# A change to a kernel

A Trainium2 kernel in Tile. Each change is traced through the code before it is run; then its result is given, and at the end why.

## The inputs

From the reference program:

~~~python
D_MODEL = 1024
BATCH = 1
SEQ = 512
DEPTH = 1
POOL_GROUPS = 4
POOL_WINDOWS = (2, 4, 8, 16)
POOL_WIDTH = D_MODEL // 2
POOL_GROUP_DIM = POOL_WIDTH // POOL_GROUPS
N_HEADS = 8
QK_NOPE_DIM = 128
QK_ROPE_DIM = 64
V_DIM = 128
Q_LORA = D_MODEL // 4
KV_LORA = D_MODEL // 8
QK_DIM = QK_NOPE_DIM + QK_ROPE_DIM
ROPE_THETA = 10000.0
Q_BLOCK = 128
D_FF = 4 * D_MODEL
EPS = 1e-6
IN_COLS = POOL_WIDTH + Q_LORA + KV_LORA + QK_ROPE_DIM + 2 * D_MODEL
SPLITS = tuple(np.cumsum([POOL_WIDTH, Q_LORA, KV_LORA, QK_ROPE_DIM, D_MODEL]).tolist())
kernel_name = "hybrid_pool_mla_gated_block"
_drawn_inputs = setup_inputs
def setup_inputs(seed: int = 0) -> dict:
    key = jax.random.key(seed)
    ks = jax.random.split(key, 24)
    L, D = DEPTH, D_MODEL
    def w(k, shape, fan_in):
        return jax.random.normal(k, shape, jnp.float32) * fan_in ** -0.5
    def gain(k, shape):
        return 1.0 + 0.01 * jax.random.normal(k, shape, jnp.float32)
    x = jax.random.normal(ks[0], (BATCH, SEQ, D), jnp.float32)
    offsets = jax.random.randint(ks[1], (BATCH, 1), 0, 1024, jnp.int32)
    positions = (jnp.arange(SEQ, dtype=jnp.int32)[None, :] + offsets).astype(jnp.int32)
    return {
        "x": x,
        "positions": positions,
        "g_mix": gain(ks[2], (L, D)),
        "w_in": w(ks[3], (L, D, IN_COLS), D),
        "b_gate": 0.01 * jax.random.normal(ks[4], (L, 2 * D), jnp.float32),
        "pool_w": w(ks[5], (L, POOL_GROUPS, POOL_GROUP_DIM, POOL_GROUP_DIM), POOL_GROUP_DIM),
        "pool_scale": gain(ks[6], (L, POOL_WIDTH)),
        "w_pool_proj": w(ks[7], (L, POOL_WIDTH, D), POOL_WIDTH),
        "g_q": gain(ks[8], (L, Q_LORA)),
        "w_uq": w(ks[9], (L, Q_LORA, N_HEADS * QK_DIM), Q_LORA),
        "g_kv": gain(ks[10], (L, KV_LORA)),
        "w_ukv": w(ks[11], (L, KV_LORA, N_HEADS * (QK_NOPE_DIM + V_DIM)), KV_LORA),
        "w_attn_proj": w(ks[12], (L, N_HEADS * V_DIM, D), N_HEADS * V_DIM),
        "w_out": w(ks[13], (L, D, D), D),
        "g_mlp": gain(ks[14], (L, D)),
        "w_mlp_in": w(ks[15], (L, D, D_FF), D),
        "w_mlp_out": w(ks[16], (L, D_FF, D), D_FF),
        "g_final": gain(ks[17], (D,)),
    }
def setup_inputs(seed=0):
    import zlib
    import numpy as np
    out = dict(_drawn_inputs(seed))
    spreads = {}
    factors = {'g_mix': 8.0,
     'b_gate': 37.645,
     'pool_scale': 39.856,
     'g_q': 41.95,
     'g_kv': 44.45,
     'g_mlp': 40.453,
     'g_final': 32.812}
    for name, (base, spread) in spreads.items():
        noise = np.random.default_rng([zlib.crc32(name.encode()), seed]).standard_normal(out[name].shape)
        drawn = base * np.exp(spread * noise) if base else spread * noise
        out[name] = __import__('jax').numpy.asarray(drawn.astype(out[name].dtype))
    for name, factor in factors.items():
        out[name] = (out[name] * factor).astype(out[name].dtype)
    return out
~~~

## The kernel

This version passes the check below. Parts that the changes do not touch are left out, as marked.

~~~python
import math
from contextlib import ExitStack
import numpy as np
import concourse.bass as bass
import concourse.tile as tile
from concourse import mybir
from concourse._compat import with_exitstack
from concourse.masks import make_identity, make_causal_mask
F32 = mybir.dt.float32
F32R = mybir.dt.float32r
I32 = mybir.dt.int32
AF = mybir.ActivationFunctionType
# ... lines 13 to 15 left out
P = 128
S = 512
D = 1024
NT = S // P
KD = D // P
# ... lines 21 to 24 left out
QL = 256
KVL = 128
PW = 512
WINDOWS = (2, 4, 8, 16)
FF = 4096
EPS = 1e-6
SCALE = 1.0 / math.sqrt(DN + DR)
C_Q = PW
C_GA = PW + QL + KVL + DR
C_GB = C_GA + D
# ... lines 35 to 41 stand in the diff
                 w_out, g_mlp, w_mlp_in, w_mlp_out, g_final, inv_freq, inv_count, out):
    nc = tc.nc
    def pool(stack, name, bufs=1, space=None, side=None):
        kw = {} if space is None else {"space": space}
        if side is not None:
            kw["side"] = side
        return stack.enter_context(tc.tile_pool(name=name, bufs=bufs, reuse_waits="tile", **kw))
    def f32(ap):
        return ap.bitcast(F32)
    def split(src, hi, lo, lo_eng=None):
        nc.scalar.copy(hi, src)
        (lo_eng or nc.vector).tensor_tensor(out=lo, in0=src, in1=f32(hi), op=ALU.subtract)
    def mm3(acc, whi, wlo, ahi, alo, first, last):
        nc.tensor.matmul(acc, whi, ahi, start=first, stop=False)
        nc.tensor.matmul(acc, whi, alo, start=False, stop=False)
        nc.tensor.matmul(acc, wlo, ahi, start=False, stop=last)
    const = pool(ctx, "const")
    wp = pool(ctx, "wp")
    small = pool(ctx, "small", bufs=4)
    spill = ctx.enter_context(tc.tile_pool(name="spill", bufs=1, space=bass.MemoryType.DRAM))
    ident = const.tile([P, P], F32, name="ident")
    mask = const.tile([P, P], F32, name="mask")
    neghalf = const.tile([P, 2], F32, name="neghalf")
    vec = const.tile([P, 20], F32, name="vec")
    bg, psc = vec[:, :2 * KD], vec[:, 2 * KD:]
    def rstd_of(ms, n, tag):
        v = small.tile([P, n], F32, name=tag + "v", tag=tag + "v")
        nc.vector.tensor_scalar_add(v, ms, EPS)
        r = small.tile([P, n], F32, name=tag + "r", tag=tag + "r")
        nc.gpsimd.tensor_tensor(out=r, in0=v, in1=neghalf[:, :n], op=ALU.pow)
        return r
    nchunk = [0]
# ... lines 74 to 80 stand in the diff
            nc.sync.dma_start(view(raw), src)
        if parts:
            return raw, hi, lo
        split(raw[:, :cols], hi[:, :cols], lo[:, :cols])
        return hi, lo
    def chunk(src, a, b, own=None):
        v = lambda t: t[:, :a * b].rearrange("p (a b) -> p a b", a=a)
        hi, lo = load_chunk([(v, src)], a * b, own=own)
        return v(hi), v(lo)
    w_in_v = w_in.rearrange("(k p) c -> p k c", p=P)
    x_v = x.rearrange("(t p) d -> t p d", p=P)
    def proj_t(acc, w, a_hi, a_lo, k0, k1, kn):
        whi, wlo = w
        for k in range(k0, k1):
            mm3(acc, whi[:, k, :], wlo[:, k, :], a_hi[:, k, :], a_lo[:, k, :], k == 0, k == kn - 1)
    def norm_rows(xt, t, g_bc, tmp, tag):
        junk = tmp.tile([P, D], F32, name=f"{tag}junk{t}", tag="junk", bufs=1)
        ms = small.tile([P, 1], F32, name=f"{tag}ms{t}", tag=tag + "ms")
        nc.scalar.activation(junk, xt, AF.Square, scale=1.0 / math.sqrt(D), accum_out=ms)
        r = rstd_of(ms, 1, tag)
        h = tmp.tile([P, D], F32, name=f"{tag}h{t}", tag="hrow")
        for c in range(2):
            cs = slice(c * 512, (c + 1) * 512)
            nc.vector.scalar_tensor_tensor(out=h[:, cs], in0=xt[:, cs], scalar=r, in1=g_bc[:, cs],
                                           op0=ALU.mult, op1=ALU.mult)
        return h
    def transpose_rows(h, t, hi, lo, psT, tag):
        for half in range(2):
            pt = psT.tile([P, 4, P], F32, name=f"{tag}pt{t}_{half}", tag="T")
            for j in range(4):
                k = half * 4 + j
                nc.tensor.transpose(pt[:, j, :], h[:, k * P:(k + 1) * P], ident)
            dst = (slice(None), slice(half * 4, half * 4 + 4), slice(t * P, (t + 1) * P))
            split(pt, hi[dst], lo[dst])
# ... lines 115 to 127 left out
    qr = lat.tile([P, NT, NH * DR], F32, name="qr")
# ... lines 129 to 131 left out
    NG = FF // P // FFG
    HALF = FFG // 2
    QB = {"11": (0, 0), "12": (1, 0), "21": (0, 1), "22": (1, 1)}
    def block(q, name):
        kh, fh = QB[name]
        c = (q * FFG + fh * HALF) * P
        return w1_v[:, kh * 4:kh * 4 + 4, c:c + HALF * P]
    IN_DRAM = [(q, n) for q in range(NG) for n in ((1, 3, 2, 4) if q == 0 else (1, 3))]
    sums = {(q, n): spill.tile([P, 4, HALF * P], F32, name=f"S{n}_{q}") for q, n in IN_DRAM}
    def sum_copies():
        for q, n in IN_DRAM:
            nc.scalar.dma_start(sums[q, n], block(q, {1: "21", 3: "11", 2: "11", 4: "12"}[n]))
            yield
    def sum_adds():
        for q, n in IN_DRAM:
            src = block(q, "22") if n == 1 else block(q, "21") if n == 3 else sums[q, 1 if n == 2 else 2]
            nc.gpsimd.dma_start(sums[q, n], src, accum_op=ALU.add)
            yield
    copies, adds = sum_copies(), sum_adds()
    psT = pool(early, "psT", bufs=2, space=bass.MemoryType.PSUM)
    psM = pool(early, "psM", bufs=4, space=bass.MemoryType.PSUM)
    psS = pool(early, "psS", bufs=2, space=bass.MemoryType.PSUM)
    vs, qs, hs, vw, ww = {}, {}, {}, {}, {}
    def project_w(h):
        if h % 2 == 0:
# ... lines 157 to 160 left out
            split(vr.rearrange("p a b -> p (a b)"), vwh, vwl)
# ... lines 162 to 167 left out
        split(wr, wh, wl)
        ww[h] = wh, wl
    def project(h):
        if h % 2 == 0:
            vwh, vwl = vw.pop(h)
            v_hi = pj.tile([P, NT, 2 * DV], F32R, name=f"vhi{h}", tag="vhi")
            v_lo = pj.tile([P, NT, 2 * DV], F32R, name=f"vlo{h}", tag="vlo")
            for t2 in range(2):
                ps = psM.tile([P, 2, 2 * DV], F32, name=f"vps{h}_{t2}", tag="mm")
                for j in range(2):
                    tok = slice((2 * t2 + j) * P, (2 * t2 + j + 1) * P)
                    a = ps[:, j, :]
                    nc.tensor.matmul(a, ckv_hi[:, tok], vwh, start=True, stop=False)
                    nc.tensor.matmul(a, ckv_hi[:, tok], vwl, start=False, stop=False)
                    nc.tensor.matmul(a, ckv_lo[:, tok], vwh, start=False, stop=True)
                ts2 = slice(2 * t2, 2 * t2 + 2)
                split(ps, v_hi[:, ts2, :], v_lo[:, ts2, :])
            pt = psT.tile([P, S], F32, name=f"qrt{h}", tag="T")
            for t in range(NT):
                nc.tensor.transpose(pt[:, t * P:(t + 1) * P], qr[:, t, h * DR:(h + 2) * DR], ident)
            for j in range(2):
                q2 = pj.tile([P, S], F32R, name=f"qst{h + j}", tag=f"qst{j}")
                mine, other = slice(j * DR, (j + 1) * DR), slice((1 - j) * DR, (2 - j) * DR)
                nc.scalar.copy(q2[mine], pt[mine])
                nc.vector.tensor_tensor(out=q2[other], in0=pt[mine], in1=f32(q2[mine]), op=ALU.subtract)
                qs[h + j] = q2
                vs[h + j] = v_hi, v_lo
        wh, wl = ww.pop(h)
# ... lines 196 to 199 left out
        ps = psM.tile([P, S], F32, name=f"qps{h}", tag="mm")
        proj_t(ps, (wh, wl), cq_hi, cq_lo, 0, 2, 2)
        nc.scalar.mul(q_hi, ps, SCALE)
        nc.vector.scalar_tensor_tensor(out=q_lo, in0=ps, scalar=SCALE, in1=f32(q_hi),
                                       op0=ALU.mult, op1=ALU.subtract)
        ps = psM.tile([P, S], F32, name=f"kps{h}", tag="mm")
        mm3(ps, wh[:, 2, :], wl[:, 2, :], ckv_hi, ckv_lo, True, True)
        split(ps, k_hi, k_lo)
        hs[h] = q_hi, q_lo, k_hi, k_lo
    with ExitStack() as pre:
# ... lines 210 to 217 left out
        pos_i = tb.tile([P, NT], I32, name="pos_i")
        frq = tb.tile([P, 32], F32, name="frq")
        xs = [tmp.tile([P, D], F32, name=f"x{t}", tag="xt", bufs=4) for t in range(NT)]
        g_bc = tmp.tile([P, D], F32, name="g_bc", tag="g_bc", bufs=1)
# ... lines 222 to 230 left out
        lraw = [load_chunk([(lv, w_in_v[:, 2 * c:2 * c + 2, C_Q:C_Q + LAT])], 2 * LAT, True) for c in range(4)]
        lw = [(lv(hi), lv(lo)) for _, hi, lo in lraw]
# ... lines 233 to 246 left out
        ck, sk, cq, sq = (tb.tile([P, NT, 2, 32], F32, name=n) for n in ("ck", "sk", "cq", "sq"))
        def rotary_tables():
            pos_f = tb.tile([P, NT], F32, name="pos_f")
            nc.vector.tensor_copy(pos_f, pos_i)
            ang = tb.tile([P, NT, 32], F32, name="ang")
            for t in range(NT):
                nc.vector.tensor_scalar_mul(ang[:, t, :], frq, pos_f[:, t:t + 1])
            yield
            kk = tb.tile([P, NT, 32], F32, name="kk")
            magic = 12582912.0
            two_pi = 2.0 * math.pi
            def parts(c, bits):
                got, rest = [], c
                for b in bits:
                    q = 2.0 ** (math.floor(math.log2(abs(rest))) - b + 1)
                    piece = math.floor(rest / q) * q
                    got.append(piece)
                    rest -= piece
                return got + [float(np.float32(rest))]
            for period, bits in ((4096.0 * two_pi, (7, 7, 7)), (two_pi, (8, 12))):
                nc.vector.tensor_scalar(out=kk, in0=ang, scalar1=1.0 / period, scalar2=magic,
                                        op0=ALU.mult, op1=ALU.add)
                nc.vector.tensor_scalar_add(kk, kk, -magic)
                yield
                for n, piece in enumerate(parts(period, bits)):
                    nc.vector.scalar_tensor_tensor(out=ang, in0=kk, scalar=-piece, in1=ang,
                                                   op0=ALU.mult, op1=ALU.add)
                    if n % 2:
                        yield
# ... lines 276 to 278 left out
            neg_abs = tb.tile([P, NT, 32], F32, name="neg_abs")
            nc.vector.scalar_tensor_tensor(out=neg_abs, in0=ang, scalar=-1.0, in1=ang,
                                           op0=ALU.mult, op1=ALU.min)
            yield
            nc.scalar.activation(ck[:, :, 0, :], neg_abs, AF.Sin, bias=hpi)
            nc.scalar.activation(sk[:, :, 1, :], ang, AF.Sin)
            yield
# ... lines 286 to 291 left out
        def latents_mm(t, ks, passes):
            if t not in lat_ps:
                lat_ps[t] = psM.tile([P, 512], F32, name=f"lat{t}", tag="mm"), []
            ps, done = lat_ps[t]
            tok = slice(t * P, (t + 1) * P)
            for k in ks:
                whi, wlo = lw[k // 2]
                for p in passes:
                    h, w = ((h_hi, whi), (h_lo, whi), (h_hi, wlo))[p]
                    done.append(p)
                    nc.tensor.matmul(ps[:, :LAT], h[:, k, tok], w[:, k % 2, :], start=len(done) == 1,
                                     stop=len(done) == 3 * KD)
        def latents_end(t):
            ps = lat_ps.pop(t)[0]
# ... lines 306 to 313 left out
            for a, b, n in ((0, QL, 0), (QL, QL + KVL, 1)):
                nc.vector.scalar_tensor_tensor(out=rf[:, a:b], in0=ps[:, a:b], scalar=r[:, n:n + 1],
                                               in1=gl_bc[:, a:b], op0=ALU.mult, op1=ALU.mult)
# ... lines 317 to 326 left out
        def latents_t(t):
            tok = slice(t * P, (t + 1) * P)
            pt = psS.tile([P, 4, P], F32, name=f"lpt{t}", tag="S")
            for j in range(4):
                nc.tensor.transpose(pt[:, j, :], rows[t][:, j, :], ident)
            split(pt[:, 0:2, :], cq_hi[:, :, tok], cq_lo[:, :, tok])
            split(pt[:, 2, :], ckv_hi[:, tok], ckv_lo[:, tok])
            split(pt[:, 3, :], kr_hi[:, tok], kr_lo[:, tok])
        def square(t):
            junk = tmp.tile([P, D], F32, name=f"n1junk{t}", tag="junk", bufs=1)
            ms = small.tile([P, 1], F32, name=f"n1ms{t}", tag="n1ms")
            nc.scalar.activation(junk, xs[t], AF.Square, scale=1.0 / math.sqrt(D), accum_out=ms)
            return rstd_of(ms, 1, "n1")
        def scale_rows(t, r):
            h = tmp.tile([P, D], F32, name=f"n1h{t}", tag="hrow")
            for c in range(2):
                cs = slice(c * 512, (c + 1) * 512)
                nc.vector.scalar_tensor_tensor(out=h[:, cs], in0=xs[t][:, cs], scalar=r, in1=g_bc[:, cs],
                                               op0=ALU.mult, op1=ALU.mult)
            return h
        def lat_hi(c):
            raw, hi, _ = lraw[c]
            nc.scalar.copy(hi[:, :2 * LAT], raw[:, :2 * LAT])
        def lat_lo(c, eng):
            raw, hi, lo = (t[:, :2 * LAT] for t in lraw[c])
            eng.tensor_tensor(out=lo, in0=raw, in1=f32(hi), op=ALU.subtract)
        def load_u(g):
            W["u", g] = chunk(w_in_v[:, :, g * P:(g + 1) * P], KD, P)
        def pool_in(g):
            ps = psM.tile([P, S], F32, name=f"u{g}", tag="mm")
            whi, wlo = W.pop(("u", g))
            for n, (w, a) in enumerate(((whi, h_hi), (whi, h_lo), (wlo, h_hi))):
# ... lines 359 to 361 left out
            nc.scalar.copy(u, ps)
            cur, step = u, 1
            while step < WINDOWS[g]:
                nxt = tmp2.tile([P, S], F32, name=f"win{g}_{step}", tag="win", bufs=3)
                nc.gpsimd.tensor_copy(nxt[:, :step], cur[:, :step])
                nc.gpsimd.tensor_tensor(out=nxt[:, step:], in0=cur[:, step:], in1=cur[:, :S - step], op=ALU.add)
# ... lines 368 to 391 left out
        def q_rotary(t):
            whi, wlo = qw[0]
            tok = slice(t * P, (t + 1) * P)
            ps = psS.tile([P, 512], F32, name=f"qrps{t}", tag="S")
# ... lines 396 to 418 left out
            ps = psM.tile([P, S], F32, name=f"ga{d}", tag="mm")
# ... lines 420 to 423 left out
        def pool_proj(d):
            c = slice(d % 2 * P, (d % 2 + 1) * P)
            pa = psM.tile([P, S], F32, name=f"pa{d}", tag="mm")
# ... lines 427 to 437 left out
        for _ in range(NWARM):
            nc.tensor.matmul(warm, wz[:, :P], wz, start=True, stop=True)
        rot = rotary_tables()
        C = [(2 * c, 2 * c + 1) for c in range(4)]
        HH, LH, HL = (0,), (1,), (2,)
        next(rot)
        r0 = square(0)
        next(rot)
        h0 = scale_rows(0, r0)
        r1 = square(1)
        next(rot)
        transpose_rows(h0, 0, h_hi, h_lo, psT, "n1")
        next(rot)
        lat_hi(0)
        latents_mm(0, C[0], HH)
# ... lines 453 to 456 left out
        latents_mm(0, C[0], LH)
        latents_mm(0, C[1], HH)
        lat_hi(2)
        transpose_rows(h1, 1, h_hi, h_lo, psT, "n1")
        latents_mm(0, C[1], LH)
        latents_mm(0, C[0], HL)
# ... lines 463 to 465 left out
        latents_mm(0, C[2], HH + LH)
        latents_mm(1, C[0] + C[1], HH)
        latents_mm(0, C[1], HL)
        r2 = square(2)
        latents_mm(1, C[0], LH + HL)
        latents_mm(0, C[3], HH + LH)
        latents_mm(0, C[2], HL)
        next(rot)
        r3 = square(3)
        h2 = scale_rows(2, r2)
        latents_mm(0, C[3], HL)
        latents_mm(1, C[1], LH + HL)
        next(rot)
        transpose_rows(h2, 2, h_hi, h_lo, psT, "n1")
        h3 = scale_rows(3, r3)
        for _ in rot:
            pass
        latents_mm(1, C[2] + C[3], HH + LH + HL)
        latents_end(0)
        transpose_rows(h3, 3, h_hi, h_lo, psT, "n1")
        latents_mm(2, C[0] + C[1], HH + LH + HL)
        latents_end(1)
        latents_mm(2, C[2] + C[3], HH + LH + HL)
        latents_t(0)
        latents_mm(3, C[0] + C[1], HH + LH + HL)
# ... lines 491 to 493 left out
        latents_mm(3, C[2] + C[3], HH + LH + HL)
        load_u(1)
        latents_end(3)
        pv = psT.tile([P, 20], F32, name="pv", tag="T")
        nc.tensor.transpose(pv, vrow, ident[:20, :20])
        nc.vector.tensor_copy(vec, pv)
        nrm.close()
        tmp2 = pool(mixer, "tmp2", bufs=2)
        pool_in(0)
        next(copies)
# ... lines 504 to 507 left out
        next(copies)
# ... lines 509 to 512 left out
        next(copies)
        pool_diff(1)
        load_a(0)
        split(praw, pw_hi, pw_lo)
        pool_in(3)
        next(copies)
# ... lines 519 to 521 left out
        next(copies)
# ... lines 523 to 527 left out
        next(copies)
# ... lines 529 to 533 left out
        next(copies)
# ... lines 535 to 537 left out
        mixer.close()
# ... lines 539 to 542 left out
        next(copies)
# ... lines 544 to 548 left out
        next(copies)
        next(adds)
# ... lines 551 to 553 left out
        next(copies)
# ... lines 555 to 558 left out
        next(adds)
# ... lines 560 to 570 left out
    with ExitStack() as att:
        at = pool(att, "at", bufs=2)
# ... lines 573 to 579 left out
        def scores(h, i):
            q_hi, q_lo, k_hi, k_lo = hs[h]
            q2 = qs[h]
            tok = slice(i * P, (i + 1) * P)
            n = (i + 1) * P
            nn = max(n, 2 * P)
            ps = psS.tile([P, S], F32, name=f"s{h}_{i}", tag="S")
            a = ps[:, :nn]
            nc.tensor.matmul(a, q_hi[:, tok], k_hi[:, :nn], start=True, stop=False)
            nc.tensor.matmul(a, q_hi[:, tok], k_lo[:, :nn], start=False, stop=False)
            nc.tensor.matmul(a, q_lo[:, tok], k_hi[:, :nn], start=False, stop=False)
            nc.tensor.matmul(a, q2[:, tok], kr_hi[:, :nn], start=False, stop=False)
            nc.tensor.matmul(a, q2[:, tok], kr_lo[:, :nn], start=False, stop=True)
            nc.vector.tensor_add(ps[:, tok], ps[:, tok], mask)
            nm = small.tile([P, 1], F32, name=f"nm{h}_{i}", tag="nm")
            nc.vector.tensor_reduce(out=nm, in_=ps[:, :n], axis=AX.X, op=ALU.max, negate=True)
            pr = at.tile([P, n], F32, name=f"p{h}_{i}", tag=f"pr{i}", bufs=1)
            sm = small.tile([P, 1], F32, name=f"sm{h}_{i}", tag="sm")
            nc.scalar.activation(pr, ps[:, :n], AF.Exp, bias=nm, accum_out=sm)
            rs = small.tile([P, 1], F32, name=f"rs{h}_{i}", tag="rs")
# ... lines 600 to 602 left out
        def weights_t(h, i):
            p_hi, p_lo = ps_of[h]
            pr = pr_of.pop((h, i))
            tok = slice(i * P, (i + 1) * P)
            pt = psT.tile([P, NT, P], F32, name=f"ptr{h}_{i}", tag="T")
            for j in range(i + 1):
                nc.tensor.transpose(pt[:, j, :], pr[:, j * P:(j + 1) * P], ident)
            m = min(i + 1, 3)
            split(pt[:, :m, :], p_hi[:, :m, tok], p_lo[:, :m, tok])
            if i == 3:
                split(pt[:, 3, :], p_hi[:, 2, P:2 * P], p_lo[:, 2, P:2 * P])
        def values(h):
            p_hi, p_lo = ps_of.pop(h)
            hs.pop(h)
            v_hi, v_lo = vs[h]
            hv = slice((h % 2) * DV, (h % 2 + 1) * DV)
            po = psM.tile([P, S], F32, name=f"po{h}", tag="mm")
            for j in range(NT):
                q0 = min(j, 2) * P
                a, b = (p[:, j, q0:] if j < 3 else p[:, 2, :2 * P] for p in (p_hi, p_lo))
                mm3(po[:, q0:], v_hi[:, j, hv], v_lo[:, j, hv], a, b, j == 0, j == NT - 1)
            split(po, o_hi[:, h, :], o_lo[:, h, :])
        def gate_b():
            load = lambda d: chunk(w_in_v[:, :, C_GB + d * P:C_GB + (d + 1) * P], KD, P)
            nxt = load(0)
            for d in range(KD):
                wc = nxt
                ps = psM.tile([P, S], F32, name=f"gb{d}", tag="mm")
                for k in range(KD):
                    proj_t(ps, wc, h_hi, h_lo, k, k + 1, KD)
                    if k == 3 and d + 1 < KD:
                        nxt = load(d + 1)
                    if k == KD - 1:
                        gb = at.tile([P, S], F32, name=f"gbs{d}", tag="gbs", bufs=1)
                        nc.scalar.copy(gb, ps)
                        nc.sync.dma_start(gB[:, d, :], gb)
                    yield
        steps = gate_b()
        def fill(n):
            for _ in range(n):
                next(steps)
        for h in range(NH):
# ... lines 645 to 647 left out
            next(adds)
# ... lines 649 to 665 left out
    early.close()
    keep = pool(ctx, "keep", side="right")
    xa = keep.tile([P, NT, D], F32, name="xa")
    mb_hi = keep.tile([P, 3, 4, 256], F32R, name="mb_hi")
    mb_lo = keep.tile([P, 3, 4, 256], F32R, name="mb_lo")
    psM = pool(ctx, "psM3", bufs=6, space=bass.MemoryType.PSUM)
# ... lines 672 to 676 left out
    with ExitStack() as post:
        tmp = pool(post, "tmp3", bufs=2)
        ap_v = w_attn_proj.rearrange("(k p) c -> p k c", p=P)
        for d in range(KD):
            wc = chunk(ap_v[:, :, d * P:(d + 1) * P], KD, P)
# ... lines 682 to 687 left out
            ps = psM.tile([P, S], F32, name=f"bm{d}", tag="mm")
# ... lines 689 to 692 left out
            split(y, y_hi[:, d, :], y_lo[:, d, :])
    heads.close()
    norm = ExitStack()
    tmp = pool(norm, "tmp4", bufs=2)
    def rows_mm(acc, a_hi, a_lo, w_hi, w_lo, first, last, again=False):
        nc.tensor.matmul(acc, a_hi, w_hi, start=first, stop=False, skip_group_check=again)
        nc.tensor.matmul(acc, a_hi, w_lo, start=False, stop=False, skip_group_check=again)
        nc.tensor.matmul(acc, a_lo, w_hi, start=False, stop=last, skip_group_check=again)
    wo_v = w_out.rearrange("(k p) c -> p k c", p=P)
    w2_v = w_mlp_out.rearrange("(k p) c -> p k c", p=P)
    g2 = tmp.tile([P, D], F32, name="g2", tag="g2", bufs=1)
    nc.sync.dma_start(g2, g_mlp.partition_broadcast(P))
    mT = tmp.tile([P, KD, S], F32, name="mT", tag="mT", bufs=1)
# ... lines 706 to 735 stand in the diff
            pt = psT.tile([P, 4, P], F32, name=f"n2pt{t}_{half}", tag="T")
            for j in range(4):
                k = half * 4 + j
                nc.tensor.transpose(pt[:, j, :], hrow[t][:, k * P:(k + 1) * P], ident)
            ks, tok = slice(half * 4, half * 4 + 4), slice(t * P, (t + 1) * P)
            name = f"B{half + 1}{t // 2 + 1}"
# ... lines 742 to 747 stand in the diff
    first = [(d, n) for d in range(2) for n in ("A11", "A12")]
    for c in range(2):
        cs = slice(c * 512, (c + 1) * 512)
        for t in range(NT):
            tok = slice(t * P, (t + 1) * P)
            xr = tmp.tile([P, 512], F32, name=f"xr{c}_{t}", tag="xr")
            nc.sync.dma_start(xr, x_v[t][:, cs])
            acc = psM.tile([P, 512], F32, name=f"wo{c}_{t}", tag="mm")
            for k in range(KD):
                whi, wlo = wo[c, k // 2]
                rows_mm(acc, y_hi[:, k, tok], y_lo[:, k, tok], whi[:, k % 2, :], wlo[:, k % 2, :], k == 0, k == KD - 1)
                if c == 0 and t == NT - 1 and k % 2:
# ... lines 760 to 881 stand in the diff
            row = xa[:, t, cs]
            if acc is not None:
                nc.vector.tensor_add(row, row, acc)
            width = cs.stop - cs.start
            junk = fp.tile([P, 512], F32, name=f"fjunk{t}_{n}", tag="U")
            nc.scalar.activation(junk[:, :width], row, AF.Square, scale=1.0 / math.sqrt(D), accum_out=ms[:, n:n + 1])
            nc.vector.tensor_mul(o[:, cs], row, gf[:, cs])
            nc.vector.tensor_add(v, v, ms[:, n:n + 1])
        def end():
            r = small.tile([P, 1], F32, name=f"fr{t}", tag="fr")
            nc.gpsimd.tensor_tensor(out=r, in0=v, in1=neghalf[:, 0:1], op=ALU.pow)
            nc.vector.tensor_scalar_mul(o[:, 512:], o[:, 512:], r)
            nc.sync.dma_start(out[t * P:(t + 1) * P, 512:], o[:, 512:])
            nc.scalar.activation(o[:, :512], o[:, :512], AF.Copy, scale=r)
            nc.sync.dma_start(out[t * P:(t + 1) * P, :512], o[:, :512])
# ... lines 897 to 1010 stand in the diff
            add(C[1, 1][:, t, :], V5[:, t, :])
            add(C[2, 0][:, t, :], U[:, t, :])
# ... lines 1013 to 1023 stand in the diff
    import concourse.bacc as bacc
    from concourse.bass_utils import run_bass_kernel_spmd
    nc = bacc.Bacc("TRN2", target_bir_lowering=False, num_devices=1)
    arrays, args = {}, []
    def give(name, a):
        arrays[name] = a
        args.append(nc.dram_tensor(name, a.shape, mybir.dt.from_np(a.dtype), kind="ExternalInput").ap())
    for name in _INS:
        a = np.ascontiguousarray(inputs[name])
        give(f"in_{name}", a[0] if name != "g_final" else a)
# ... lines 1034 to 1036 left out
    args.append(nc.dram_tensor("out_0", (S, D), F32, kind="ExternalOutput").ap())
# ... lines 1038 to 1040 left out
    return r.results[0]["out_0"].reshape(1, S, D)
~~~

## The check

Each version is built for the chip and then run in the instruction-level simulator with its race detector on. The run must end, and the outputs must be finite and agree with the reference within bounds. A version can fail by a data race, a semaphore race, a deadlock, NaN or inf, wrong values, a read of memory that it has not written, or a refusal by the build. The simulator fills memory that was never written with NaN and refuses most reads of bytes that still belong to an earlier tile. Tile gives a tile its slot at its first write; tiles of one tag take their slots in the order in which the code first writes them, while other ready work may be reordered; a deadlock over slots is found when the kernel is built. The race detector takes semaphore waits and drains, with what follows from them, as order. Queue order serves between TensorE's matmuls and transposes, except in the row-tile case below; on another engine it does not order a compute instruction's write after an earlier compute instruction's read, whatever the distance. It also counts as data races, when nothing orders them, two engines on one PSUM bank and 32-partition quadrant, reads included; two matmuls from different row tiles of one tiling mode into one bank and quadrant; and two Pool instructions in which different Q7 cores both read or both write the same 16 partitions, the cores being counted from each operand's start partition. A wait on an engine's compute instruction covers its earlier compute instructions. Most reads of SBUF or PSUM bytes last written under another tensor's name are refused, padding included.

## Change 1, to the kernel above

~~~diff
--- before.py
+++ after.py
@@ -35,7 +35,7 @@
 LAT = QL + KVL + DR
 FFG = 8
 NWARM = 4
-NRAW = 4
+LEAD = 3
 @with_exitstack
 def block_kernel(ctx: ExitStack, tc: tile.TileContext, x, positions, g_mix, w_in, b_gate,
                  pool_w, pool_scale, w_pool_proj, g_q, w_uq, g_kv, w_ukv, w_attn_proj,
@@ -74,7 +74,7 @@
     def load_chunk(srcs, cols, parts=False, own=None):
         n = nchunk[0]
         nchunk[0] += 1
-        raw = wp.tile([P, 1024], F32, name=f"raw{n}", tag="raw", bufs=NRAW)
+        raw = wp.tile([P, 1024], F32, name=f"raw{n}", tag=f"raw{n % 4}", bufs=1)
         hi = (own or wp).tile([P, 1024], F32R, name=f"whi{n}", tag="whi", bufs=4)
         lo = (own or wp).tile([P, 1024], F32R, name=f"wlo{n}", tag="wlo", bufs=4)
         for view, src in srcs:
@@ -706,30 +706,9 @@
     wp2 = pool(norm, "wp2")
     order = ExitStack()
     order.enter_context(tc.manual_schedule(engines=ENGINES))
-    hrow, wo, up_w, chain = {}, {}, {}, {}
+    hrow, wo, up_w = {}, {}, {}
     def load_out(c, k2):
         wo[c, k2] = chunk(wo_v[:, 2 * k2:2 * k2 + 2, c * 512:(c + 1) * 512], 2, 512)
-    def load_form(q, d, name, own=None):
-        v = lambda t: t.rearrange("p (a b) -> p a b", a=4)
-        cols = slice(d * 256, (d + 1) * 256)
-        n = name[0] == "S" and (q, int(name[1]))
-        if n in sums or not n:
-            src = (sums[n] if n else block(q, name[1:]))[:, :, cols]
-            raw = fp.tile([P, 1024], F32, name=f"XA{q}_{d}", tag="X", bufs=1) if q and name == "A11" else None
-            if raw is not None:
-                nc.sync.dma_start(v(raw), src)
-            else:
-                raw, hi, lo = load_chunk([(v, src)], 1024, True, own=own)
-        else:
-            raw = chain[q, d]
-            nc.gpsimd.dma_start(v(raw), block(q, {"S2": "11", "S4": "12"}[name])[:, :, cols], accum_op=ALU.add)
-        if (name == "A11" and q) or raw is chain.get((q, d)):
-            up_w[q, d, name] = pair_of(raw, 4)
-        else:
-            split(raw, hi, lo)
-            up_w[q, d, name] = v(hi), v(lo)
-        if name == "S1" and q:
-            chain[q, d] = raw
     M = {n: (mb_hi[:, i], mb_lo[:, i]) for i, n in enumerate(("B11", "B21", "B22"))}
     def transpose_norm(t):
         for half in range(2):
@@ -742,6 +721,9 @@
             if name != "B12":
                 hi, lo = (v[:, :, t % 2 * P:(t % 2 + 1) * P] for v in M[name])
                 split(pt, hi, lo)
+            yield ks, tok, pt
+    def keep_rows(blocks):
+        for ks, tok, pt in blocks:
             nc.scalar.copy(mT[:, ks, tok], pt)
     for k2 in range(4):
         load_out(0, k2)
@@ -760,122 +742,207 @@
                     load_out(1, k // 2)
             nc.vector.tensor_add(xa[:, t, cs], xr, acc)
             if c == 1:
+                blocks = list(transpose_norm(t - 1)) if t else []
                 hrow[t] = norm_rows(xa[:, t, :], t, g2, tmp, "n2")
-                if t:
-                    transpose_norm(t - 1)
-                load_form(0, *first[t], own=wp2)
+                keep_rows(blocks)
+                d, n = first[t]
+                up_w[0, d, n] = chunk(block(0, n[1:])[:, :, d * 256:(d + 1) * 256], 4, 256, own=wp2)
     mid.close()
     mf = pool(ctx, "mf", side="right")
     t_hi = mf.tile([P, 4, 4, 256], F32R, name="t_hi")
     t_lo = mf.tile([P, 4, 4, 256], F32R, name="t_lo")
     M.update({f"T{i + 1}": (t_hi[:, i], t_lo[:, i]) for i in range(4)})
-    def up_mm(q, d, name, form, acc, fresh=False):
-        whi, wlo = up_w.pop((q, d, name))
+    def up_mm(w, form, acc, fresh=False):
+        whi, wlo = w
         bhi, blo = M[form]
         for j in range(2):
             js = slice(j * P, (j + 1) * P)
             for k in range(4):
-                for n, (w, b) in enumerate(((whi, bhi), (whi, blo), (wlo, bhi))):
-                    nc.tensor.matmul(acc[:, j, :], w[:, k, js], b[:, k, :], start=fresh and j + k + n == 0,
+                for n, (u, b) in enumerate(((whi, bhi), (whi, blo), (wlo, bhi))):
+                    nc.tensor.matmul(acc[:, j, :], u[:, k, js], b[:, k, :], start=fresh and j + k + n == 0,
                                      stop=j == 1 and k == 3 and n == 2, skip_group_check=not fresh)
     def bank(name, ps=psM, tag="mm"):
         return ps.tile([P, 2, 256], F32, name=name, tag=tag)
-    def start_up(q, d, ps=psM, tag="mm"):
-        a = bank(f"a{q}_{d}", ps, tag)
-        up_mm(q, d, "A11", "B11", a, fresh=True)
-        b = bank(f"b{q}_{d}")
-        nc.scalar.copy(b, a)
-        return a, b
-    ab = [start_up(0, 0), start_up(0, 1)]
-    transpose_norm(3)
+    banks = {}
+    def fork(q, d, new, old):
+        banks[q, d, new] = bank(f"{new}{q}_{d}")
+        for j in range(2):
+            nc.scalar.copy(banks[q, d, new][:, j, :], banks[q, d, old][:, j, :])
     for d in range(2):
-        up_mm(0, d, "A12", "B21", ab[d][0])
+        banks[0, d, "a"] = bank(f"a0_{d}")
+        up_mm(up_w[0, d, "A11"], "B11", banks[0, d, "a"], fresh=True)
+        fork(0, d, "b", "a")
+    keep_rows(transpose_norm(3))
+    for d in range(2):
+        up_mm(up_w[0, d, "A12"], "B21", banks[0, d, "a"])
     B = {f"B{k + 1}{c + 1}": mT[:, 4 * k:4 * k + 4, c * 256:(c + 1) * 256] for k in range(2) for c in range(2)}
     tf = [tmp.tile([P, 4, 256], F32, name=f"tf{i}", tag="tf") for i in range(4)]
-    nc.vector.tensor_sub(tf[0], B["B11"], B["B12"])
-    split(tf[0], *M["T1"])
-    nc.vector.scalar_tensor_tensor(out=tf[1], in0=tf[0], scalar=-1.0, in1=B["B22"], op0=ALU.mult, op1=ALU.subtract)
-    split(tf[1], *M["T2"])
-    nc.vector.tensor_sub(tf[2], B["B22"], B["B12"])
-    split(tf[2], *M["T3"])
-    nc.vector.scalar_tensor_tensor(out=tf[3], in0=tf[1], scalar=-1.0, in1=B["B21"], op0=ALU.mult, op1=ALU.subtract)
-    split(tf[3], *M["T4"])
-    order.close()
+    def row_form(i):
+        if i == 0:
+            nc.vector.tensor_sub(tf[0], B["B11"], B["B12"])
+        elif i == 2:
+            nc.vector.tensor_sub(tf[2], B["B22"], B["B12"])
+        else:
+            nc.vector.scalar_tensor_tensor(out=tf[i], in0=tf[i // 2], scalar=-1.0, in1=B["B22" if i == 1 else "B21"],
+                                           op0=ALU.mult, op1=ALU.subtract)
+        split(tf[i], *M[f"T{i + 1}"])
+    A11, S3, S1, S2, A22, A12 = range(1, 7)
+    A21 = S4 = 0
+    UP_ORDER = ((0, "A11"), (0, "S1"), (0, "A12"), (1, "S1"), (1, "A11"), (0, "S2"), (0, "S3"), (0, "A22"), (1, "S2"),
+                (0, "S4"), (1, "A12"), (1, "S3"), (1, "S4"), (1, "A22"))
+    FIRST_ORDER = tuple((d, n) for d, n in ((0, "S1"), (1, "S1"), (0, "S2"), (0, "S3"), (0, "S4"), (0, "A22"), (1, "S2"),
+                                            (1, "S3"), (1, "S4"), (1, "A22")))
+    DOWN_ORDER = (("1", A11, "11"), ("7", S3, "T3"), ("5", S1, "T1"), ("3", S4, "22"),
+                  ("6", S2, "T2"), ("2", A12, "21"), ("4", A22, "T4"))
+    CHAIN = ("raw0", "X")
+    PLAIN = ("raw1", "raw2", "raw3")
+    chunks, plain = [], 0
+    for q in range(NG):
+        for d, n in UP_ORDER if q else FIRST_ORDER:
+            cols = slice(d * 256, (d + 1) * 256)
+            follows = q and n in ("S2", "S4")
+            if follows:
+                src = [block(q, "11" if n == "S2" else "12")]
+            else:
+                src = [sums[q, int(n[1])] if n[0] == "S" else block(q, n[1:])]
+            chained = q and n in ("S1", "S2", "S4")
+            chunks.append(dict(key=(q, d, n), a=4, src=[v[:, :, cols] for v in src], follows=follows,
+                               slot=CHAIN[1 - d] if chained else PLAIN[plain % 3]))
+            plain += not chained
+        f0 = q * FFG
+        for name, form, n in DOWN_ORDER:
+            for h in range(2):
+                k1, k2 = (slice(f0 + kh * HALF + 2 * h, f0 + kh * HALF + 2 * h + 2) for kh in range(2))
+                c1, c2 = slice(0, 512), slice(512, 1024)
+                Bq = {"11": w2_v[:, k1, c1], "12": w2_v[:, k1, c2], "21": w2_v[:, k2, c1], "22": w2_v[:, k2, c2]}
+                src = {"T1": [Bq["12"]], "T2": [Bq["22"]], "T4": [Bq["21"]], "T3": [Bq["12"], Bq["22"]]}.get(n) or [Bq[n]]
+                chained = n in ("11", "T1", "T2", "T4")
+                chunks.append(dict(key=(q, h, n), a=2, src=src, follows=n in ("T1", "T2", "T4"),
+                                   slot=CHAIN[1 - h] if chained else PLAIN[plain % 3]))
+                plain += not chained
+    for i, c in enumerate(chunks):
+        c["next"] = next((e for e in chunks[i + 1:] if e["slot"] == c["slot"]), None)
+    def load(c):
+        if not c["follows"]:
+            own = c["slot"] == "X"
+            c["raw"] = (fp if own else wp).tile([P, 1024], F32, name="r" + "_".join(map(str, c["key"])),
+                                                tag=c["slot"], bufs=1)
+        v = c["raw"].rearrange("p (a b) -> p a b", a=c["a"])
+        for n, src in enumerate(c["src"]):
+            if n or c["follows"]:
+                nc.gpsimd.dma_start(v, src, accum_op=ALU.add)
+            else:
+                nc.sync.dma_start(v, src)
+    pair, npair = {}, [0]
+    def prepare():
+        if npair[0] == len(chunks):
+            return
+        c = chunks[npair[0]]
+        npair[0] += 1
+        hi = wp.tile([P, 1024], F32R, name=f"xhi{npair[0]}", tag="whi", bufs=4)
+        lo = wp.tile([P, 1024], F32R, name=f"xlo{npair[0]}", tag="wlo", bufs=4)
+        split(c["raw"], hi, lo)
+        pair[c["key"]] = [t.rearrange("p (a b) -> p a b", a=c["a"]) for t in (hi, lo)]
+        if c["next"]:
+            if c["next"]["follows"]:
+                c["next"]["raw"] = c["raw"]
+            load(c["next"])
+    early_slots = {}
+    for c in chunks:
+        early_slots.setdefault(c["slot"], c)
+    for slot in PLAIN:
+        load(early_slots[slot])
+    row_form(0)
+    prepare()
+    row_form(1)
+    prepare()
+    row_form(2)
+    prepare()
+    row_form(3)
     norm.close()
     psT_stack.close()
     psU = pool(ctx, "psU", bufs=2, space=bass.MemoryType.PSUM)
-    A11, S3, S1, S2, A22, A12 = range(1, 7)
-    A21 = S4 = 0
     rp = pool(ctx, "rp", side="right")
     fp = pool(ctx, "fp")
-    npair = [0]
-    def pair_of(raw, a=2):
-        npair[0] += 1
-        hi = wp.tile([P, 1024], F32R, name=f"xhi{npair[0]}", tag="whi", bufs=4)
-        lo = wp.tile([P, 1024], F32R, name=f"xlo{npair[0]}", tag="wlo", bufs=4)
-        split(raw, hi, lo)
-        return [t.rearrange("p (a b) -> p a b", a=a) for t in (hi, lo)]
+    for slot in CHAIN:
+        load(early_slots[slot])
     U, V5 = (fp.tile([P, 2, 512], F32, name=n, tag=n) for n in ("U", "V5"))
-    C = {(1, c): xa[:, 2:4, c * 512:(c + 1) * 512] for c in range(2)}
-    C.update({(2, c): xa[:, 0:2, c * 512:(c + 1) * 512] for c in range(2)})
+    C = {(r, c): xa[:, 2 * r - 2:2 * r, c * 512:(c + 1) * 512] for r in (1, 2) for c in range(2)}
     forms = {}
-    def up(q, d):
-        F = fp.tile([P, 7, 2, 256], F32, name=f"F{q}_{d}", tag="F", bufs=1)
-        r_hi = rp.tile([P, 7, 2, 256], F32R, name=f"rhi{q}_{d}", tag="rhi", bufs=2)
-        r_lo = rp.tile([P, 7, 2, 256], F32R, name=f"rlo{q}_{d}", tag="rlo", bufs=2)
-        forms[q, d] = r_hi, r_lo
-        def need(*names):
-            for n in names:
-                if (q, d, n) not in up_w:
-                    load_form(q, d, n)
+    def up(q, d, n):
+        key = q, d
+        def f_tile():
+            if key not in forms:
+                forms[key] = (fp.tile([P, 7, 2, 256], F32, name=f"F{q}_{d}", tag="F", bufs=1),
+                              rp.tile([P, 7, 2, 256], F32R, name=f"rhi{q}_{d}", tag="rhi", bufs=2),
+                              rp.tile([P, 7, 2, 256], F32R, name=f"rlo{q}_{d}", tag="rlo", bufs=2))
+            return forms[key]
         def relu2(slot, src, sign=1.0):
+            F = f_tile()[0]
             nc.scalar.activation(F[:, slot], src, AF.Relu, scale=sign)
             nc.scalar.activation(F[:, slot], F[:, slot], AF.Square)
         def pairs(a, b):
+            F, r_hi, r_lo = f_tile()
             split(F[:, a:b], r_hi[:, a:b], r_lo[:, a:b])
-        if q:
-            need("A11")
-            a, b = start_up(q, d, psU, "up")
-        else:
-            a, b = ab[d]
-        need("S1")
-        e = bank(f"e{q}_{d}", psU, "up")
-        up_mm(q, d, "S1", "T1", e, fresh=True)
-        e_sb = F[:, S1]
-        nc.scalar.copy(e_sb, e)
-        need("S2")
-        up_mm(q, d, "S2", "T2", b)
-        c = bank(f"c{q}_{d}")
-        nc.scalar.copy(c, b)
-        if q:
-            need("A12")
-            up_mm(q, d, "A12", "B21", a)
-        relu2(A21, a)
-        need("S3")
-        up_mm(q, d, "S3", "T3", c)
-        v = bank(f"d{q}_{d}")
-        nc.scalar.copy(v, c)
-        need("S4")
-        up_mm(q, d, "S4", "B22", b)
-        nc.vector.tensor_add(F[:, A12], e_sb, c)
-        nc.vector.tensor_add(F[:, A11], e_sb, b)
-        relu2(A12, F[:, A12], -1.0)
-        relu2(A11, F[:, A11])
-        flat = F.rearrange("p f j c -> p f (j c)")
-        nc.vector.tensor_sub(flat[:, S3], flat[:, A21], flat[:, A11])
-        pairs(A11, S3 + 1)
-        need("A22")
-        up_mm(q, d, "A22", "T4", v)
-        relu2(A22, v, -1.0)
-        nc.vector.tensor_sub(flat[:, S1], flat[:, A21], flat[:, A22])
-        nc.vector.tensor_sub(flat[:, S2], flat[:, S1], flat[:, A11])
-        nc.vector.tensor_add(flat[:, S4], flat[:, A12], flat[:, S2])
-        pairs(S1, S2 + 1)
-        pairs(S4, S4 + 1)
-        pairs(A22, A12 + 1)
+        def bk(x):
+            return banks[q, d, x]
+        w = pair.pop((q, d, n))
+        if n == "A11":
+            banks[q, d, "a"] = bank(f"a{q}_{d}", psU, "up")
+            up_mm(w, "B11", bk("a"), fresh=True)
+            prepare()
+            fork(q, d, "b", "a")
+        elif n == "S1":
+            banks[q, d, "e"] = bank(f"e{q}_{d}", psU, "up")
+            up_mm(w, "T1", bk("e"), fresh=True)
+            prepare()
+        elif n == "A12":
+            up_mm(w, "B21", bk("a"))
+            prepare()
+        elif n == "S2":
+            up_mm(w, "T2", bk("b"))
+            prepare()
+            fork(q, d, "c", "b")
+        elif n == "S3":
+            up_mm(w, "T3", bk("c"))
+            prepare()
+            fork(q, d, "v", "c")
+            F = f_tile()[0]
+            nc.vector.tensor_add(F[:, A22], F[:, S1], bk("c"))
+            relu2(A22, F[:, A22], -1.0)
+        elif n == "A22":
+            up_mm(w, "T4", bk("v"))
+            prepare()
+            relu2(A12, bk("v"), -1.0)
+        elif n == "S4":
+            up_mm(w, "B22", bk("b"))
+            prepare()
+            F = f_tile()[0]
+            nc.vector.tensor_add(F[:, A21], F[:, S1], bk("b"))
+            relu2(A21, F[:, A21])
+        if n == ("A12" if d or not q else "S1") if q else n == "S2":
+            nc.scalar.copy(f_tile()[0][:, S1], bk("e"))
+        if n == "A12" or (not q and n == "S2"):
+            relu2(A11, bk("a"))
+            pairs(A11, A11 + 1)
+        F = forms[key][0] if key in forms else None
+        if n == "S4":
+            flat = F.rearrange("p f j c -> p f (j c)")
+            nc.vector.tensor_sub(flat[:, S3], flat[:, A21], flat[:, A11])
+            pairs(S3, S3 + 1)
+            nc.vector.tensor_sub(flat[:, S1], flat[:, A21], flat[:, A22])
+            nc.vector.tensor_sub(flat[:, S2], flat[:, S1], flat[:, A11])
+            pairs(S1, S2 + 1)
+        done.add((q, d, n))
+        if n in ("S4", "A22") and {(q, d, "S4"), (q, d, "A22")} <= done:
+            flat = F.rearrange("p f j c -> p f (j c)")
+            nc.vector.tensor_add(flat[:, S4], flat[:, A12], flat[:, S2])
+            pairs(S4, S4 + 1)
+            pairs(A22, A12 + 1)
+    done = set()
     def finish(t, gf):
         ms = small.tile([P, 4], F32, name=f"fms{t}", tag="fms")
-        o = wp.tile([P, D], F32, name=f"fo{t}", tag="raw", bufs=NRAW)
+        o = wp.tile([P, D], F32, name=f"fo{t}", tag=f"raw{t}", bufs=1)
         v = small.tile([P, 1], F32, name=f"fv{t}", tag="fv")
         nc.vector.memset(v, EPS)
         def piece(n, cs, acc):
@@ -897,114 +964,81 @@
         return piece, end
     def add(dst, src, op=ALU.add):
         nc.vector.tensor_tensor(out=dst, in0=dst, in1=src, op=op)
+    def into(dst, acc, op=ALU.add):
+        for t in range(2):
+            add(dst[:, t, :], acc[t], op)
+    def set_or_add(q, dst, acc):
+        for t in range(2):
+            if q == 0:
+                nc.scalar.copy(dst[:, t, :], acc[t])
+            else:
+                add(dst[:, t, :], acc[t])
     def down(q):
-        f0, last = q * FFG, q == NG - 1
-        B = {}
-        for name, kh, c in (("11", 0, 0), ("12", 0, 1), ("22", 1, 1), ("21", 1, 0)):
-            for h in range(2):
-                k = f0 + kh * HALF + 2 * h
-                B[name, h] = w2_v[:, k:k + 2, c * 512:(c + 1) * 512]
-        X = {}
-        def fetch(name):
-            for h in range(2):
-                own = (name, h) == ("11", 0)
-                X[name, h] = (fp if own else wp).tile([P, 1024], F32, name=f"X{name}_{q}_{h}",
-                                                      tag="X" if own else "raw", bufs=1 if own else NRAW)
-                nc.sync.dma_start(X[name, h].rearrange("p (a b) -> p a b", a=2), B[name, h])
-        def plus(name, src):
-            for h in range(2):
-                nc.gpsimd.dma_start(X[name, h].rearrange("p (a b) -> p a b", a=2), B[src, h], accum_op=ALU.add)
-        fetch("11")
-        fetch("12")
-        plus("12", "22")
-        fetch("22")
-        fetch("21")
-        banks, ws = {}, {}
-        steps = (("1", A11, "11", "12"), ("7", S3, "12", None), ("5", S1, "11", "22"), ("3", S4, "22", None),
-                 ("6", S2, "11", "21"), ("2", A12, "21", None), ("4", A22, "11", None))
-        def prepare(i):
-            ws[i] = [pair_of(X[steps[i][2], h]) for h in range(2)]
-            if steps[i][3]:
-                plus(steps[i][2], steps[i][3])
+        last = q == NG - 1
+        acc_of = {}
         def one(acc, fi, t, j, w, cs, again):
             ts = slice(t * P, (t + 1) * P)
-            r_hi, r_lo = forms[q, j // 2]
-            w_hi, w_lo = w[j // 2]
+            _, r_hi, r_lo = forms[q, j // 2]
+            w_hi, w_lo = w
             rows_mm(acc[:, cs], r_hi[:, fi, j % 2, ts], r_lo[:, fi, j % 2, ts], w_hi[:, j % 2, cs], w_lo[:, j % 2, cs],
                     j == 0 and not again, j == HALF - 1, again)
         def product(i, onto=None, ps=psM, tag="mm"):
-            name, form = steps[i][:2]
+            name, form, n = DOWN_ORDER[i]
             if onto:
-                acc = banks[onto]
+                acc = acc_of[onto]
             else:
-                acc = banks[name] = [ps.tile([P, 512], F32, name=f"P{name}_{q}_{t}", tag=tag) for t in range(2)]
-            w = ws.pop(i)
+                acc = acc_of[name] = [ps.tile([P, 512], F32, name=f"P{name}_{q}_{t}", tag=tag) for t in range(2)]
             for h in range(2):
+                w = pair.pop((q, h, n))
                 for t in range(2):
                     for j in (2 * h, 2 * h + 1):
                         one(acc[t], form, t, j, w, slice(0, 512), bool(onto))
+                prepare()
             return acc
-        def into(dst, acc, op=ALU.add):
-            for t in range(2):
-                add(dst[:, t, :], acc[t], op)
-        def set_or_add(dst, acc):
-            for t in range(2):
-                if q == 0:
-                    nc.scalar.copy(dst[:, t, :], acc[t])
-                else:
-                    add(dst[:, t, :], acc[t])
-        prepare(0)
-        prepare(1)
         p1 = product(0)
         if last:
             into(C[1, 0], p1)
         else:
-            set_or_add(U, p1)
-        prepare(2)
+            set_or_add(q, U, p1)
         p7 = product(1)
         into(C[2, 1], p7)
         into(C[2, 0], p7, ALU.subtract)
-        prepare(3)
         p5 = product(2, ps=psU if last else psM, tag="up" if last else "mm")
         if last:
             into(C[2, 1], p5)
         else:
-            set_or_add(V5, p5)
-        prepare(4)
+            set_or_add(q, V5, p5)
         p3 = product(3, onto="5" if last else None)
         into(C[1, 1], p3)
-        prepare(5)
         p6 = product(4, onto="1" if last else None)
-        if last:
-            into(C[1, 1], p6, ALU.subtract)
-            into(C[2, 1], p6, ALU.subtract)
-        else:
+        if not last:
             into(U, p6)
-        prepare(6)
-        if last:
-            into(C[2, 0], p6)
-        p2 = product(5, onto=None if last else "1")
-        if not last:
+            p2 = product(5, onto="1")
             into(C[1, 0], p2)
             into(C[2, 0], product(6))
             return
         gf = fp.tile([P, D], F32, name="gf", tag="F", bufs=1)
         nc.sync.dma_start(gf, g_final.partition_broadcast(P))
-        done = {t: finish(t, gf) for t in range(NT)}
+        into(C[1, 1], p6, ALU.subtract)
+        into(C[2, 1], p6, ALU.subtract)
+        into(C[2, 0], p6)
+        end = {t: finish(t, gf) for t in range(NT)}
+        for t in (0, 1):
+            end[t][0](0, slice(512, 1024), None)
+        p2 = product(5)
+        for t in (0, 1):
+            end[t][0](1, slice(0, 512), p2[t])
+            end[t][1]()
         for t in (2, 3):
-            done[t][0](0, slice(512, 1024), None)
-            done[t][0](1, slice(0, 512), p2[t - 2])
-            done[t][1]()
-        for t in (0, 1):
-            done[t][0](0, slice(512, 1024), None)
-        w = ws.pop(6)
+            end[t][0](0, slice(512, 1024), None)
+        w = [pair.pop((q, h, "T4")) for h in range(2)]
         for t in range(2):
             for n, cs in enumerate((slice(0, 512),) if t == 0 else (slice(0, 256), slice(256, 512))):
-                bank = psM.tile([P, 512], F32, name=f"P4_{q}_{t}_{n}", tag="mm")
+                acc = psM.tile([P, 512], F32, name=f"P4_{q}_{t}_{n}", tag="mm")
                 for j in range(HALF):
-                    one(bank, A22, t, j, w, cs, False)
-                done[t][0](1 + n, cs, bank[:, cs])
-            done[t][1]()
+                    one(acc, A22, t, j, w[j // 2], cs, False)
+                end[2 + t][0](1 + n, cs, acc[:, cs])
+            end[2 + t][1]()
     def flush():
         for t in range(2):
             add(C[1, 1][:, t, :], U[:, t, :], ALU.subtract)
@@ -1013,11 +1047,12 @@
             add(C[2, 1][:, t, :], U[:, t, :], ALU.subtract)
             add(C[2, 1][:, t, :], V5[:, t, :])
     for q in range(NG):
-        for d in range(2):
-            up(q, d)
+        for d, n in UP_ORDER if q else FIRST_ORDER:
+            up(q, d, n)
         if q == NG - 1:
             flush()
         down(q)
+    order.close()
 _INS = ["x", "positions", "g_mix", "w_in", "b_gate", "pool_w", "pool_scale", "w_pool_proj", "g_q",
         "w_uq", "g_kv", "w_ukv", "w_attn_proj", "w_out", "g_mlp", "w_mlp_in", "w_mlp_out", "g_final"]
 def kernel(**inputs):
~~~

### Trace

1. Hunks in order.
- Constants: `NRAW` becomes `LEAD`, which no printed line uses.
- `load_chunk`: `raw` takes tag `raw{n % 4}` with bufs=1 in place of one tag with four slots.
- wo phase: `load_form` and `chain` go. `transpose_norm` becomes a generator and `keep_rows` does the copies to `mT`. `chunk(..., own=wp2)` loads the first four up weights.
- Up phase: `fork`, `row_form`, a `chunks` list over slots raw0..raw3 and X, and `load`/`prepare`. `up` handles one weight form per call, and `C` takes its row halves in natural order.
- `finish`: `o` takes tag `raw{t}`, bufs=1.
- `down`: weights come from `pair`, one `prepare()` per half product, with a reordered tail for the last q.
- `order.close()` moves from before `norm.close()` to the very end.

2. Does the relabelling keep the arithmetic? Up forms: a = C11; e + b = C12; `relu2(A22, ..., -1.0)` takes e + c, which is C22 with flipped sign; `relu2(A12, bk("v"), -1.0)` takes C21. Block (feature half, token half) transposes into the down operand (token half, feature half), so A11, A21, A22, A12 now hold the natural halves. `C` with rows `2*r-2:2*r` matches. The old code swapped token halves in both places. Consistent.

3. Is `if n == ("A12" if d or not q else "S1") if q else n == "S2"` parsed well? It reads as (n == ...) if q, else n == "S2". For q ≥ 1 and d = 0 it fires at S1, for d = 1 at A12, and for q = 0 at S2. Each precedes S3 and S4 of that d, which read `F[:, S1]` as e, and S4 overwrites S1 only afterwards. The values exist before use.

4. F has one slot. For q ≥ 1, F{q}_1 is first written at (1, A12), after (0, S4), which ends F{q}_0 because (0, A22) came earlier. For q = 0, (1, S2) follows (0, A22). No cycle there.

5. PSUM. psU at q ≥ 1 holds a0, e0, e1, a1 in two slots: e0 is read out at (0, S1) and a0 at (0, A12), both before e1 and a1. psM at q = 0 gives a0, b0, a1, b1, c0, then v0 as the sixth; c1 needs a0's slot, which was read out at (0, S2). Six slots suffice.

6. Row forms: `tf[i // 2]` gives tf[0] for i = 1 and tf[1] for i = 3, as before. tf has four tiles under tag "tf"; with the two default slots, tf[2] takes tf[0]'s after row_form(1), and tf[3] takes tf[1]'s. Row_form(3) reads tf[1] while writing tf[3]. Could that clash? Slots go to free memory: tf[2]'s last read is its own split at row_form(2), so slot 0 is free and tf[3] can take it. Closed.

7. Chunk pipeline. Three `prepare()` calls run up front; then every `up` call and every half of a product prepares one. After k chunks are consumed, 3 + k are prepared. Four whi slots hold the pair just consumed, two waiting pairs and the new one, whose predecessor's matmuls are already issued. First trips: chunks 0, 1, 2 sit in raw1, raw2, raw3, and their successors are plain too, so `fp` is not needed before it is made. `load(early_slots["X"])` comes after `fp`. Fine.

8. Chains: `slot=CHAIN[1 - h]` puts h = 0 in X and h = 1 in raw0. Sequence for raw0 in down: "11" h1, then T1, T2, T4 accumulated by `nc.gpsimd.dma_start(v, src, accum_op=ALU.add)` into the same tile. Its last reader is therefore the split of (q, 1, "T4"), the very last chunk of each q.

9. Last trip, q = 3. The list has 24 + 3·28 = 108 chunks. DOWN_ORDER positions: "11", T3, T1, 22, T2 take ten halves, then 21 h0, 21 h1, T4 h0, T4 h1. After `p6 = product(4, ...)`, 104 are consumed, so 107 are prepared. The one unprepared chunk is T4 h1, sitting in raw0.

10. What is written next? After p6: `for t in (0, 1): end[t][0](0, slice(512, 1024), None)`, and only then `p2 = product(5)`. The piece for t = 0 runs `nc.vector.tensor_mul(o[:, cs], row, gf[:, cs])`, the first write of fo0, tag `raw0`, bufs=1. Its slot is still held by the chain tile until the T4 h1 split has read it. That split comes from the first `prepare()` inside product(5), later in the code, and its low part is `(lo_eng or nc.vector).tensor_tensor(...)` on the same VectorE.

11. Could the scheduler move the split ahead of the write? Data allows it: the T4 h1 split needs only its raw tile, a whi slot and a wlo slot. Free scheduling would let it through. But `order.enter_context(tc.manual_schedule(engines=ENGINES))` is now closed only by the final `order.close()`, so this tail lies inside it, where the old tail lay outside. `ENGINES` stands in unprinted lines; the name and the hand-placed `prepare()` calls indicate that code order is kept on each listed engine. If VectorE is listed, its `tensor_mul` waits for a slot that a later VectorE subtract must free.

12. Does another path release raw0 earlier? `load(c["next"])` is the only reuse, and T4 h1 of q = 3 has no next. The release depends on every accessor of the tile, the VectorE subtract of T4 h1 included. The cycle is mul(fo0) → release raw0 → subtract(T4 h1) → queue position after mul(fo0). VectorE's queue is strict FIFO, so nothing overtakes at run time.

13. Remaining tail: fo1 takes raw1, a plain slot, and all plain chunks are prepared by then. fo2 and fo3 come after product(5). gf takes F's slot after `pairs` of (3, 1). P4 takes three psM banks, which are free by then. No second cycle shows.

14. Other suspicions: each two-input VectorE operation added has at most one PSUM input (`F[:, S1]` with `bk("c")` or `bk("b")`). Forked banks still receive a ScalarE copy and then start=False matmuls; the Trainium skill says ScalarE writes leave the bits alone, so the bits come from full-bank earlier products (512 columns each), and accumulation holds.

15. Weighing: arithmetic, banks and chains close. The one fault found is fo0 on raw0 against the unprepared T4 h1, a slot wait that in-order issue cannot satisfy. It would be met while the kernel is built. Its remaining uncertainty is how strictly the manual schedule holds code order. The forecast is a deadlock.

Verdict before the run: it deadlocks (chance of passing: 23 in 100).

### Result

The version deadlocked.

~~~text
DeadlockException: Deadlock detected!
Tile fo0_6551 (needed by I-6568, InstTensorTensor from kernel.py::955) is waiting for a slot of tag 'raw0' of pool 'wp' (bufs=1); all of that tag's slots are held by r3_1_11_6182.
If the tiles on a line above must be live at the same time, raise bufs= for their tag or give some of them another tag.
  line 1073, in kernel: with tile.TileContext(nc) as tc:
~~~

## Trying a fix

Steps 9 to 12 found it: `fo0_6551`, first written by I-6568, needs `raw0`, while `r3_1_11_6182` still awaits the T4 h1 split inside `product(5)`. `raw1` to `raw3` are already fully prepared there, so rotating the output tags leaves `raw0` to `fo3`, written after that split.

~~~diff
--- before.py
+++ after.py
@@ -943,5 +943,5 @@
     def finish(t, gf):
         ms = small.tile([P, 4], F32, name=f"fms{t}", tag="fms")
-        o = wp.tile([P, D], F32, name=f"fo{t}", tag=f"raw{t}", bufs=1)
+        o = wp.tile([P, D], F32, name=f"fo{t}", tag=f"raw{(t + 1) % 4}", bufs=1)
         v = small.tile([P, 1], F32, name=f"fv{t}", tag="fv")
         nc.vector.memset(v, EPS)
~~~

After `p6`, 107 of 108 chunks are prepared, so fo0 and fo1 find `raw1` and `raw2` released by earlier splits. `fo2` takes `raw3`, and `fo3` takes `raw0`, both after `product(5)` has prepared the last chunk. Four tags still serve four outputs of the same size, so space is unchanged. The remaining risk is a race or wrong value that the build stop hid, since no simulation of this version has yet been shown. Chance of passing: 85 in 100.

The patched version passed the check.

The run confirms that the slot cycle is gone and that no second fault stood behind it in the simulator; the patched version was not run on a chip. The patch cures the fault and gives up no part of the change: the four outputs keep four single-slot tags. An extra `prepare()` between `p6` and the first `end[t][0]` call would be another place to mend, untested here.

## Why change 1 failed

A tile gets its slot at its first write and needs a free one; the rule comes from the check. Before the change, `raw` was one tag with `NRAW` slots, so any free one would serve. The last `down` also ran `prepare(6)` ahead of every `finish` piece, and `order` had been closed before `norm.close()`, so the tail was outside the manual schedule.

On a chip. The build stops while the instructions are being ordered, so no program exists and nothing reaches a chip.

The trace in hindsight. Steps 9 and 10 decided it: 24 + 3·28 = 108 chunks, 107 prepared after `p6`, and fo0's first write ahead of the `prepare()` that splits the last one. Step 6 first gives tf[3] the slot of tf[1], which `row_form(3)` still reads, and then corrects itself to the slot of tf[2]. Step 11 rested on the unprinted `ENGINES` and inferred that code order is kept on VectorE; the result agrees with that, though the message does not print the engine list.

To carry over. When a change puts a region under a hand-ordered schedule and moves tiles to single-slot tags, check at each first write whether the slot's previous holder has had its last use, counting the later chunks that are loaded into the same tile. If that last use stands later in the code, ask whether it must wait for the first write, through the order kept on an engine or through data; where it must, the two deadlock, and where it need not, the first write only waits.
